# A change to a kernel

A Trainium2 kernel in raw Bass. Each change is traced through the code before it is run; then its result is given, and at the end why.

## The inputs

From the reference program:

~~~python
D_MODEL = 1024
BATCH = 1
SEQ = 1024
DEPTH = 1
D_MIX = D_MODEL
ROPE_THETA = 500000.0
Q_BLOCK = 128
NSA_HEADS = 8
NSA_KV_GROUPS = 2
NSA_HPG = NSA_HEADS // NSA_KV_GROUPS
NSA_HEAD_DIM = 64
NSA_ROPE_DIM = NSA_HEAD_DIM // 4
CMP_BLOCK = 32
CMP_STRIDE = 16
CMP_HIDDEN = 4 * NSA_HEAD_DIM
SLC_BLOCK = 64
SLC_TOPK = 16
WINDOW = 512
FORCE_SCORE = 1e9
MLA_HEADS = 8
MLA_NOPE_DIM = 64
MLA_ROPE_DIM = 32
MLA_V_DIM = 64
MLA_Q_RANK = 384
MLA_KV_RANK = 256
D_FF = 2816
ALPHA = (2.0 * DEPTH) ** 0.25
BETA = (8.0 * DEPTH) ** -0.25
N_MOD = 9
EPS = 1e-5
NSA_Q = NSA_HEADS * NSA_HEAD_DIM
NSA_KV = NSA_KV_GROUPS * NSA_HEAD_DIM
NSA_GATE = 3 * NSA_HEADS
IN_SIZES = [NSA_Q] + [NSA_KV] * 6 + [NSA_GATE, MLA_Q_RANK, MLA_KV_RANK, MLA_ROPE_DIM]
D_IN = sum(IN_SIZES)
kernel_name = "hymba_nsa_mla_macaron_deepnorm_adaln"
_drawn_inputs = setup_inputs
def setup_inputs(seed: int = 0) -> dict:
    key = jax.random.key(seed)
    ks = jax.random.split(key, 24)
    n = lambda k, shape, s: jax.random.normal(k, shape, jnp.float32) * s
    L = DEPTH
    return {
        "x": n(ks[0], (BATCH, SEQ, D_MODEL), 1.0),
        "c": n(ks[1], (BATCH, D_MODEL), 1.0),
        "w_ada": n(ks[2], (L, D_MODEL, N_MOD * D_MODEL), 0.25 * D_MODEL ** -0.5),
        "b_ada": n(ks[3], (L, N_MOD * D_MODEL), 0.01),
        "ln_g": 1.0 + n(ks[4], (L, 3, D_MODEL), 0.02),
        "ln_b": n(ks[5], (L, 3, D_MODEL), 0.02),
        "ffn1_wg": n(ks[6], (L, D_MODEL, D_FF), D_MODEL ** -0.5),
        "ffn1_wu": n(ks[7], (L, D_MODEL, D_FF), D_MODEL ** -0.5),
        "ffn1_wd": n(ks[8], (L, D_FF, D_MODEL), BETA * D_FF ** -0.5),
        "w_in": n(ks[9], (L, D_MODEL, D_IN), D_MODEL ** -0.5),
        "cmp_k_pos": n(ks[10], (L, CMP_BLOCK, NSA_HEAD_DIM), 0.02),
        "cmp_k_w1": n(ks[11], (L, CMP_BLOCK * NSA_HEAD_DIM, CMP_HIDDEN), (CMP_BLOCK * NSA_HEAD_DIM) ** -0.5),
        "cmp_k_w2": n(ks[12], (L, CMP_HIDDEN, NSA_HEAD_DIM), CMP_HIDDEN ** -0.5),
        "cmp_v_pos": n(ks[13], (L, CMP_BLOCK, NSA_HEAD_DIM), 0.02),
        "cmp_v_w1": n(ks[14], (L, CMP_BLOCK * NSA_HEAD_DIM, CMP_HIDDEN), (CMP_BLOCK * NSA_HEAD_DIM) ** -0.5),
        "cmp_v_w2": n(ks[15], (L, CMP_HIDDEN, NSA_HEAD_DIM), CMP_HIDDEN ** -0.5),
        "mla_q_norm": 1.0 + n(ks[16], (L, MLA_Q_RANK), 0.02),
        "mla_kv_norm": 1.0 + n(ks[17], (L, MLA_KV_RANK), 0.02),
        "mla_w_uq": n(ks[18], (L, MLA_Q_RANK, MLA_HEADS * (MLA_NOPE_DIM + MLA_ROPE_DIM)), MLA_Q_RANK ** -0.5),
        "mla_w_ukv": n(ks[19], (L, MLA_KV_RANK, MLA_HEADS * (MLA_NOPE_DIM + MLA_V_DIM)), MLA_KV_RANK ** -0.5),
        "w_out": n(ks[20], (L, D_MIX, D_MODEL), BETA * D_MIX ** -0.5),
        "ffn2_wg": n(ks[21], (L, D_MODEL, D_FF), D_MODEL ** -0.5),
        "ffn2_wu": n(ks[22], (L, D_MODEL, D_FF), D_MODEL ** -0.5),
        "ffn2_wd": n(ks[23], (L, D_FF, D_MODEL), BETA * D_FF ** -0.5),
    }
def setup_inputs(seed=0):
    import zlib
    import numpy as np
    out = dict(_drawn_inputs(seed))
    spreads = {}
    factors = {'b_ada': 7.767,
     'cmp_k_pos': 50.813,
     'cmp_k_w1': 3.713,
     'cmp_k_w2': 3.694,
     'cmp_v_pos': 64.0,
     'mla_q_norm': 8.0,
     'mla_kv_norm': 8.0}
    for name, (base, spread) in spreads.items():
        noise = np.random.default_rng([zlib.crc32(name.encode()), seed]).standard_normal(out[name].shape)
        drawn = base * np.exp(spread * noise) if base else spread * noise
        out[name] = __import__('jax').numpy.asarray(drawn.astype(out[name].dtype))
    for name, factor in factors.items():
        out[name] = (out[name] * factor).astype(out[name].dtype)
    return out
~~~

## The kernel

This version passes the check below. Parts that the changes do not touch are left out, as marked.

~~~python
from contextlib import ExitStack
import concourse.bass as bass
from concourse import mybir
F32 = mybir.dt.float32
F32R = mybir.dt.float32r
ALU = mybir.AluOpType
ACT = mybir.ActivationFunctionType
AX = mybir.AxisListType.X
P = 128
HALF = 512
T = 1024
D = 1024
# ... lines 13 to 21 left out
HD = 64
HEADS = 8
GROUPS = 2
HPG = HEADS // GROUPS
# ... lines 26 to 31 left out
COL_CQ = COL_GATE + N_GATE
# ... lines 33 to 38 left out
MD = HD + ROPE_M
COL_QM = HEADS * HD
LATENT_OUT = [COL_CQ + HALF] + [COL_QM + c * P for c in range(HEADS // 2 - 1)]
NSA_SCALE = HD ** -0.5
# ... lines 43 to 45 left out
CMP_PAD = 64
CMP_STRIDE = 16
CMP_BLOCK = 32
CMP_PAIRS = CMP_BLOCK // 2
CMP_HIDDEN = 4 * HD
WINDOW_BLOCKS = 4
# ... lines 52 to 55 left out
    def __init__(self, nc, stage, side="left"):
        self.nc, self.stage, self.side, self.stack, self.sems = nc, stage, side, ExitStack(), []
# ... lines 58 to 63 left out
    def sb(self, name, shape, dt=F32):
        return self.stack.enter_context(self.nc.sbuf_tensor(f"{self.stage}_{name}", shape, dt, side=self.side))
# ... lines 66 to 73 left out
    for at, n in enumerate(vectors):
# ... lines 75 to 77 left out
class Turn:
# ... lines 79 to 83 left out
        self.turned, self.placed, self.lo_done = s.sem("turned"), s.sem("placed"), s.sem("lo_done")
# ... lines 85 to 97 left out
    def act(self, act, m):
        tiles, hi, lo, scale, shift = self.units[m]
# ... lines 100 to 113 left out
    def dve(self, dve, m):
        tiles, hi, lo, scale, shift = self.units[m]
# ... lines 116 to 154 left out
class Normalise:
# ... lines 156 to 160 left out
        self.rstd = s.sb(name + "rstd", [P, TT])
# ... lines 162 to 180 left out
    def invert(self, dve, i):
# ... lines 182 to 184 left out
        dve.scalar_tensor_tensor(out=self.minus_mean[:, i:i + 1], in0=self.mv[:, i, 0:1], scalar=-1.0,
                                 in1=self.rstd[:, i:i + 1], op0=ALU.mult, op1=ALU.mult).then_inc(self.factored, 1)
# ... lines 187 to 195 left out
    def normalise(self, act, i):
        act.wait_ge(self.factored, i + 1)
        x = self.x_sb[:, i, :]
        act.activation(x, x, ACT.Identity, scale=self.rstd[:, i:i + 1], bias=self.minus_mean[:, i:i + 1]).then_inc(self.normed, 1)
# ... lines 200 to 214 left out
RING, SLOTS, LANES = 5, 7, 4
# ... lines 216 to 230 left out
    return sum(32 if step_of(at)[0] in (P1, P4, P2) else 16 for at in range(q % SLOTS, q + 1, SLOTS))
# ... lines 232 to 286 left out
class SplitFfn:
    def __init__(self, nc, s, stage, wg, wu, wd, h_dram, ident, plan):
# ... lines 289 to 328 left out
        self.placed, self.turned = s.sem("placed"), s.sem("turned")
# ... lines 330 to 353 left out
        last = 0
        for (g, w), at in SLOT.items():
# ... lines 356 to 376 left out
    def store_hidden(self, sp, f):
        if f:
            sp.wait_ge(self.h_out, 32 * f)
        places = ((1, self.u3[:, f % 2, :]), (0, self.c12[:, :]))
        for half, place in places if f > 1 else places[::-1]:
            sp.wait_ge(self.h_made, half_made(f, half))
            sp.dma_start(self.h_dram[f, :, half * HALF:(half + 1) * HALF], place).then_inc(self.h_out, 16)
# ... lines 384 to 392 left out
    def round_weight(self, act, f, w):
# ... lines 394 to 397 left out
        act.activation(self.b_hi[w][:, :], self.block_of(w), ACT.Copy).then_inc(self.rounded, 1)
    def round_plain(self, act, f, w):
# ... lines 400 to 403 left out
        act.activation(self.b_hi[slot][:, :], self.block_of(w), ACT.Copy).then_inc(self.rounded, 1)
# ... lines 405 to 413 left out
    def turn(self, pe, x, uf, m):
        at, k = divmod(m, KC)
# ... lines 416 to 421 left out
        last.then_inc(self.turned, 1)
    def place(self, act, uf, m, scale, shift):
        at, k = divmod(m, KC)
        blk = self.plan.quarters[at]
        c = blk % 2 * KC + k
        act.wait_ge(self.turned, m + 1)
# ... lines 428 to 440 left out
    def round_blend(self, act, uf, name, k):
# ... lines 442 to 444 left out
        act.activation(self.a_hi[name][:, k, :], self.blend_place(uf, name, k), ACT.Copy).then_inc(self.a_rounded[name], 1)
# ... lines 446 to 473 left out
        a, _, bank, joins = next(p for p in PRODUCTS if p[1] == w)
# ... lines 475 to 501 left out
        bank, a, slot = 4 * f + PLACE[what], f"a{t + 1}{d + 1}", SLOT[f, w]
# ... lines 503 to 516 left out
    def keep_p1(self, act, f):
# ... lines 518 to 520 left out
        act.activation(self.u2[:, :], self.banks[:, 4 * (f % 2), :], ACT.Copy).then_inc(self.copied, 1)
    def mix(self, dve, f, n):
        bank = self.banks[:, 4 * (f % 2) + (1, 2, 3, 2, 3)[n], :]
        u2, u3 = self.u2[:, :], self.u3[:, f % 2, :]
        out, base = ((u2, u2), (u3, u2), (u3, u3), (self.c21[:, :], u2), (self.c12[:, :], u2))[n]
# ... lines 526 to 538 left out
        if n == 4:
            dve.scalar_tensor_tensor(out=out, in0=base, scalar=-1.0, in1=bank, op0=ALU.mult, op1=ALU.subtract).then_inc(self.mixed, 1)
        else:
            dve.tensor_tensor(out, base, bank, ALU.add).then_inc(self.mixed, 1)
# ... lines 543 to 565 left out
        bank = self.banks[:, 4 * f + PLACE[f"u{t}"], :]
# ... lines 567 to 597 left out
    def fill(self, sp, n):
# ... lines 599 to 605 left out
        if p in (P1, P5, P4, P2):
            f, row = {P1: (0, 0), P5: (1, 1), P4: (1, 1), P2: (1, 0)}[p]
            sp.wait_ge(self.h_out, 32 * (2 * j + f + 1))
            sp.dma_start(h, self.hidden_at(2 * j + f, row)).then_inc(done, 16)
# ... lines 610 to 626 left out
    def add_hidden(self, pool, p, j):
# ... lines 628 to 635 left out
        f, row = {P6: (0, 0), P3: (1, 0)}[p]
        pool.wait_ge(self.h_out, 32 * (2 * j + f + 1))
        pool.dma_start(self.pair[:, j, 0:HALF], self.hidden_at(2 * j + f, row), accum_op=ALU.add).then_inc(done, 16)
# ... lines 639 to 678 left out
    def round_step(self, act, n):
# ... lines 680 to 688 left out
        for part in parts_of(n):
            act.activation(self.d_hi[n % RING][:, part], self.operand(n, part), ACT.Copy).then_inc(self.d_rounded, 1)
    def split_step(self, dve, n):
        m, parts = n % RING, parts_of(n)
        for at, part in enumerate(parts):
            dve.wait_ge(self.d_rounded, cut_no(n) - len(parts) + at + 1)
# ... lines 695 to 708 left out
    def multiply(self, pe, n, i):
        p, j = STEP[n]
        hi, lo = self.d_hi[n % RING], self.d_lo[n % RING]
        rows = slice(i * P, (i + 1) * P)
        for at, (h, w) in enumerate(((hi, hi), (hi, lo), (lo, hi))):
# ... lines 714 to 734 left out
    def step_over(self, eng, n):
# ... lines 736 to 738 left out
        else:
            eng.wait_ge(self.stepped, sum(at < PAIRS - 1 for _, at in STEP[:n + 1]))
    def keep(self, act, n):
        for at, p in COPIES:
# ... lines 743 to 746 left out
            for i in range(4):
                act.wait_ge(self.y_done, 4 * p + i + 1)
                act.activation((self.p1, self.p7, self.p5)[p][:, i, :], self.banks[:, 4 * QUAD[p] + i, :], ACT.Copy).then_inc(self.kept, 1)
# ... lines 750 to 756 left out
        bank = self.banks[:, 4 * QUAD[p] + i, :]
# ... lines 758 to 804 left out
def feed_forward_first(nc, c, w_ada, b_ada, ln_g, ln_b, x, rope_table, weights, h_dram, ident, ones, table, shift, scale, silu_c,
# ... lines 806 to 816 left out
    sums = [ffn.banks[:, at, 0:EARLY * KC] for at in (0, ByColumns.late_ring[0])]
# ... lines 818 to 825 left out
    columns = ffn.banks[:, 0, 0:2 * DC].rearrange("p (v c) -> p v c", v=2)
# ... lines 827 to 835 left out
        for at, rows in ((0, ln_g[0].rearrange("n (c p) -> (n c) p", p=P)), (3 * DC, ln_b[0].rearrange("n (c p) -> (n c) p", p=P)),
                         (6 * DC, b_ada[:, 0:EARLY * D].rearrange("l (n p) -> (l n) p", p=P))):
# ... lines 838 to 903 left out
    def _(act):
# ... lines 905 to 907 left out
        act.activation(cols[:, :], ps[:, 0:8 * DC], ACT.Copy).then_inc(cols_out, 1)
# ... lines 909 to 959 left out
        for n in range(1, STEPS):
            ffn.round_step(act, n)
            ffn.keep(act, n)
            if GROW_FROM <= n < GROW_FROM + TT:
                i = n - GROW_FROM
                act.wait_ge(ffn.x_back[i], 16)
                act.activation(x_sb[:, i, :], x_sb[:, i, :], ACT.Copy, scale=ALPHA).then_inc(ffn.grown, 1)
# ... lines 967 to 978 left out
    def _(dve):
        def weigh_early(h, k):
            dve.wait_ge(w_in[h][k], 16)
            part = early_part[:, h, :, :]
            if k == 0:
                dve.tensor_scalar(part, early_w[:, h, k, :, :], silu_c[:, k:k + 1], None, ALU.mult).then_inc(early, 1)
# ... lines 985 to 1147 left out
def feed_forward_last(nc, weights, h_dram, x_rows, gate_dram, norm_rows, ident, x_early, x_sb, uf, gate, h_raw, rest, n, norm_cols, shift,
# ... lines 1149 to 1152 left out
    s.sb("base", [P, 32])
# ... lines 1154 to 1170 left out
    def _(sp):
# ... lines 1172 to 1179 left out
        for f in range(1, FC):
            if f + 1 < FC:
                ffn.load_next(sp, f)
            if f == 2:
                ffn.blended(sp)
                sp.dma_start(gate[:, :], gate_dram.to_broadcast([P, D])).then_inc(ffn.gate_in, 16)
                for rows, place in zip(norm_rows, (g_row, b_row)):
                    sp.dma_start(place[:, :], rows.to_broadcast([P, D])).then_inc(ffn.rows_in, 16)
# ... lines 1188 to 1203 left out
        for n in range(LAG, STEPS):
# ... lines 1205 to 1214 left out
            if n == ROWS_AT:
                for row, place in zip(out_rows[1], (g_row, b_row)):
                    sp.dma_start(place[:, :], row.to_broadcast([P, D])).then_inc(out_in, 16)
# ... lines 1218 to 1260 left out
    def _(act):
# ... lines 1262 to 1311 left out
        for f in range(2, FC):
# ... lines 1313 to 1324 left out
            if f == FETCH_AT[0] - 1:
                act.wait_ge(ffn.rows_in, 32)
                for row in (g_row, b_row):
                    act.activation(row[:, :], row[:, :], ACT.Copy, scale=ALPHA).then_inc(rows_scaled, 1)
# ... lines 1329 to 1335 left out
        for i in range(TT // 2, TT):
            final.root(act, i)
            if i < SHARED:
                act.wait_ge(centred, i - TT // 2 + 1)
                act.wait_ge(final.inverted, i + 1)
                act.activation(x_sb[:, i, :], x_sb[:, i, :], ACT.Copy, scale=final.rstd[:, i:i + 1]).then_inc(final.normed, 1)
    @block.vector
    def _(dve):
# ... lines 1344 to 1354 left out
        dve.tensor_tensor(gain[:, :], norm_cols[:, 0, n, :], scale, ALU.mult).then_inc(folded, 1)
        dve.tensor_tensor(offset[:, :], norm_cols[:, 1, n, :], scale, ALU.mult).then_inc(offset_scaled, 1)
# ... lines 1357 to 1442 left out
        for i in range(TT // 2, TT):
# ... lines 1444 to 1454 left out
            dve.reciprocal(final.rstd[:, i:i + 1], final.std[:, i:i + 1]).then_inc(final.inverted, 1)
# ... lines 1456 to 1487 left out
class Chunks:
    SLOTS = 4
    def __init__(self, s, w_dram, width, gate_dram=None, begun=False, places=None):
        self.width, self.gate_dram, self.begun, self.places = width, gate_dram, begun, places
# ... lines 1492 to 1509 left out
    def ahead(self, sp):
# ... lines 1511 to 1514 left out
def project_in(nc, stage, chunks, blocks, x_sb, n_norm, norm_cols, shift, scale, ident, ones, part_late, gate_dram, shifts, scales,
# ... lines 1516 to 1518 left out
    with Scope(nc, stage) as s:
        hi, lo, hi_ready, split = chunks.hi, chunks.lo, chunks.hi_ready, chunks.split
        masks = Masks(s, *masks_of)
# ... lines 1522 to 1536 left out
        def place(which, n, c):
# ... lines 1538 to 1581 left out
        def _(act):
            def make_hi(n, c):
# ... lines 1584 to 1587 left out
                act.activation(place(0, n, c), raw[:, k, :], ACT.Copy).then_inc(hi_ready, 1)
            def take(n, tiles):
                for i in tiles:
                    act.wait_ge(row_done, n * TT + i + 1)
                    act.activation(out[:, i, bass.ds(n * width, width)], acc[:, i, 0:width], ACT.Copy).then_inc(taken, 1)
            act.wait_ge(folded, 2)
            for kind, m in opening:
# ... lines 1595 to 1598 left out
                if kind == "weight" and m == slots:
                    act.wait_ge(cols_summed, 1)
                    for v, part in enumerate((1.0, 0.5)):
                        act.activation(gate[:, v, :], cols[:, v, :], ACT.Copy, scale=part, bias=part).then_inc(gate_made, 1)
# ... lines 1603 to 1621 left out
        def _(dve):
            def make_lo(n, c):
                dve.wait_ge(hi_ready, n * DC + c + 1)
                dve.tensor_tensor(place(1, n, c), raw[:, c % slots, :], place(0, n, c).bitcast(F32), ALU.subtract).then_inc(split, 1)
            dve.tensor_tensor(gain[:, :], norm_cols[:, 0, n_norm, :], scale, ALU.mult).then_inc(folded, 1)
            dve.tensor_tensor(offset[:, :], norm_cols[:, 1, n_norm, :], scale, ALU.mult).then_inc(offset_scaled, 1)
# ... lines 1628 to 1636 left out
            dve.wait_ge(turn.turned, units)
# ... lines 1638 to 1699 left out
class ProjectOut:
# ... lines 1701 to 1708 left out
    def place(self, which, q):
# ... lines 1710 to 1721 left out
    def act(self, act):
        slots = Chunks.SLOTS
        for q in range(2 * DC):
            if q < DC:
                act.activation(self.u_hi[:, :, q, :].rearrange("p a (i n) -> p a i n", n=P),
                               self.u_raw[q].rearrange("p (a i) n -> p a i n", a=2), ACT.Copy).then_inc(self.u_hi_done, 1)
# ... lines 1728 to 1734 left out
            act.activation(self.place(0, q), self.chunks.raw[:, q % slots, :], ACT.Copy).then_inc(self.hi_ready, 1)
    def low(self, dve, q):
# ... lines 1737 to 1747 left out
        dve.tensor_tensor(self.place(1, q), raw, self.place(0, q).bitcast(F32), ALU.subtract).then_inc(self.split, 1)
    def take(self, dve, n, i):
        dve.wait_ge(self.row_done, n * TT + i + 1)
        at = self.out[:, i, n * HALF:(n + 1) * HALF]
# ... lines 1752 to 1785 left out
def rope_rows(eng, at, heads, half, cos, sin, tmp, ticks):
    sem, n = ticks
    x1, x2 = at[:, :, 0:half], at[:, :, half:2 * half]
    wide = lambda table: table.unsqueeze(1).to_broadcast([P, heads, half])
# ... lines 1790 to 1792 left out
    eng.tensor_tensor(a, x1, wide(cos), ALU.mult).then_inc(sem, 1)
    eng.tensor_tensor(b, x2, wide(sin), ALU.mult).then_inc(sem, 1)
    eng.tensor_tensor(c, x2, wide(cos), ALU.mult).then_inc(sem, 1)
    eng.tensor_tensor(d, x1, wide(sin), ALU.mult).then_inc(sem, 1)
# ... lines 1797 to 1818 left out
        at = h[:, i, self.col:self.col + self.heads * self.width].rearrange("p (h d) -> p h d", d=self.width)
        at = at[:, :, self.width - ROPE_M:self.width]
        self.ticks = rope_rows(eng, at, self.heads, half, cos, sin, self.tmp, self.ticks)
def sparse_inputs(nc, stage, h, table, gates, ident, pos, w1_sb, w_in, w2, k_hi, k_lo, v, kc_hi, kc_lo, vc, rstd):
    with Scope(nc, stage) as s:
        x2 = s.sb("x2", [P, 2, GROUPS, HALF])
        blocks = s.sb("blocks", [P, 2, CMP_PAIRS, GROUPS, CMP_PAD])
# ... lines 1826 to 1829 left out
        sums = s.sb("sums", [P, 2, TT])
# ... lines 1831 to 1838 left out
        turned, moved_act, moved_dve = s.sem("turned"), s.sem("moved_act"), s.sem("moved_dve")
# ... lines 1840 to 1847 left out
        keys = [(br, half) for br in range(2) for half in range(2)]
# ... lines 1849 to 1865 left out
        def _(pe):
            def turn(n):
# ... lines 1868 to 1876 left out
                t.then_inc(turned, 1)
# ... lines 1878 to 1903 left out
        def _(pool):
            pool.memset(blocks[:, :, :, :, N_CMP:CMP_PAD], 0.0).then_inc(padded, 1)
# ... lines 1906 to 1908 left out
        def _(act):
            for n in (0, 2):
                act.wait_ge(turned, n + 1)
                move(act, n, lambda to, at: act.activation(to, at, ACT.Copy)).then_inc(moved_act, 1)
            for n, (br, half) in enumerate(keys):
                act.wait_ge(turned, len(tokens) + n + 1)
                for g in range(GROUPS):
                    for place in range(2):
                        act.activation(k_hi[place * HD:(place + 1) * HD, br, g, half * HALF:(half + 1) * HALF],
                                       tp[g * HD:(g + 1) * HD, n % 4, :], ACT.Copy).then_inc(hi_done, 1)
            for br in range(2):
                for g in range(GROUPS):
                    rows = h[:, :, col_v[br] + g * HD:col_v[br] + (g + 1) * HD]
                    act.activation(v[:, br, g, :, 0:HD], rows, ACT.Copy).then_inc(v_hi_done, 1)
# ... lines 1923 to 1932 left out
            for n, (col, rank) in enumerate(LATENTS):
                act.activation(root[:, n, :], sums[:, n, :], ACT.Sqrt, scale=1.0 / rank, bias=eps[:, 0:1]).then_inc(rooted, 1)
# ... lines 1935 to 1938 left out
            act.activation(kc_hi[:, :, :], kc_ps[:, :, :], ACT.Copy).then_inc(c_hi_done, 1)
            act.wait_ge(out_done, 2)
            for twice in range(2):
                act.activation(vc[twice * CMP_PAD:(twice + 1) * CMP_PAD, :, 0:HD], vc_ps[0:CMP_PAD, :, :], ACT.Copy).then_inc(c_hi_done, 1)
            act.activation(gates[:, :, :], h[:, :, COL_GATE:COL_GATE + N_GATE], ACT.Exp, scale=-1.0).then_inc(gate_exped, 1)
        @block.vector
        def _(dve):
            dve.memset(eps[:, :], EPS).then_inc(eps_set, 1)
            for kv in range(2):
                n = 2 * kv + 1
                dve.wait_ge(turned, n + 1)
# ... lines 1950 to 1982 left out
        self.ident, self.ident_r, self.causal, self.window, self.compressed = ident, ident_r, causal, window, compressed
# ... lines 1984 to 1994 left out
        last = m[:, 2 * P:self.width].rearrange("p (i n) -> p i n", n=CMP_PAD)
# ... lines 1996 to 2004 left out
class LatentWeights:
# ... lines 2006 to 2012 left out
    def ahead(self, sp):
# ... lines 2014 to 2016 left out
        with self.nc.allow_non_contiguous_dma(reason="two norms' gains, one column each chunk"):
            for place, row in ((self.gain[:, 0:q_chunks], self.q_norm), (self.gain[:, q_chunks:], self.kv_norm)):
                sp.dma_start(place, row[0].rearrange("(c p) -> p c", p=P)).then_inc(self.gain_in, 16)
class LatentInputs:
# ... lines 2021 to 2029 left out
            s.sb("base", [P, 192])
# ... lines 2031 to 2057 left out
    def pool(self, pool):
        for n, (raw, hi, lo, c, landed) in enumerate(self.chunks):
            pool.wait_ge(self.hi_ready, n + 1)
            pool.tensor_tensor(lo[:, c, :], raw[:, c, :], hi[:, c, :].bitcast(F32), ALU.subtract).then_inc(self.split, 1)
    def weight(self, act, n):
        raw, hi, lo, c, landed = self.chunks[n]
        act.wait_ge(landed, 16)
        act.activation(hi[:, c, :], raw[:, c, :], ACT.Copy).then_inc(self.hi_ready, 1)
# ... lines 2066 to 2069 left out
    def values_act(self, act):
        for kind, n in self.order:
# ... lines 2072 to 2075 left out
            else:
                act.wait_ge(self.v_done, n + 1)
                act.activation(self.v[:, :, n, 0:HD], self.values(n), ACT.Copy).then_inc(self.v_hi_done, 1)
    def queries_act(self, act, i):
        for n in (2 * i, 2 * i + 1):
# ... lines 2081 to 2083 left out
            act.activation(at, self.q_banks[n % 3][:, 0:self.half_q], ACT.Copy, scale=MLA_SCALE).then_inc(self.q_taken, 1)
# ... lines 2085 to 2118 left out
            for c in range(self.q_chunks):
                for m, (a, w) in enumerate(((self.q_hi, self.uq_hi), (self.q_hi, self.uq_lo), (self.q_lo, self.uq_hi))):
                    last = pe.matmul(self.q_banks[n % 3][:, 0:self.half_q], a[:, c, i * P:(i + 1) * P],
                                     w[:, c, e * self.half_q:(e + 1) * self.half_q], start=(c == 0 and m == 0),
                                     stop=(c == self.q_chunks - 1 and m == 2))
            last.then_inc(self.q_done, 1)
BANKS = 3
# ... lines 2126 to 2133 stand in the diff
        self.widths = widths
        self.mask_of = mask_of
        self.value_of = value_of
        self.group, self.opens, self.closes = group, opens, closes
        self.gate = gate
        self.before = before
        self.terms = terms
        self.stage_price = stage_price
        self.one_block = max(widths) < P
        self.together = 4 if max(widths) <= T // 4 else 2 if max(widths) <= T // 2 else 1
        self.room = room
    def columns(self, row, width=None):
        at = row % self.together * (self.keys if self.one_block else T // self.together)
        return slice(at, at + (self.widths[row] if width is None else width))
    def parts(self, row):
        w = self.widths[row]
        if self.halved(row):
            return [(0, w // 2, 0), (w // 2, w, HALF)]
# ... lines 2152 to 2158 stand in the diff
        return bank[:, self.columns(row)]
    def kept(self, row, rows):
# ... lines 2161 to 2166 stand in the diff
    kind, n, k = step
    if kind == "stage":
        return u.stage_price if isinstance(k, int) or k[0] == "k" else 4 * matmul_price(P)
    if kind == "score":
        wide = [c1 - c0 for r in range(k, k + u.together) for c0, c1, at in u.parts(r)]
# ... lines 2172 to 2178 stand in the diff
    return cols // P * matmul_price(P)
def act_price(u, step):
    kind, n, k = step
    if kind == "score":
        return sum(u.widths[k:k + u.together]) * 0.84 + 232 * u.together
    if kind == "stage":
        return 780 if isinstance(k, int) or k[0] == "r" else 477
    return (4 - u.first_row(u.blocks[k])) * P * 0.83 + 52 if kind == "turn" else 530
def dve_price(u, step):
    kind, n, k = step
    if kind == "score":
        ops = 1 if min(u.widths) == max(u.widths) else u.together
# ... lines 2191 to 2196 left out
def pool_price(u, step):
    kind, n, k = step
    own = 145 + (4 - u.first_row(u.blocks[k])) * u.keys * 1.67
# ... lines 2200 to 2202 left out
def plan(units, copies, first, slack):
    scoring, turning, applying, factors, weighing, folding = [], [], [], [], [], []
    for n, u in enumerate(units):
        at = len(scoring) - 1 if n else 0
# ... lines 2207 to 2214 left out
    scores = [x for x in scoring if x[0] == "score"]
# ... lines 2216 to 2220 left out
    before = lambda n: max((m for m in range(n) if units[m].room is units[n].room), default=None)
# ... lines 2222 to 2226 left out
    place = {e: [0] * len(streams[e]) for e in order}
# ... lines 2228 to 2264 left out
        for engine in order:
# ... lines 2266 to 2279 left out
        engine, (start, _, i, x) = choice
# ... lines 2281 to 2289 left out
class Attend:
    def __init__(self, nc, stage, units, staging, folding, ident, ident_r, copies, first, slack, ahead=None, beside=None, behind=None):
        self.units, self.staging, self.folding, self.ident, self.ident_r, self.copies = units, staging, folding, ident, ident_r, copies
        self.ahead, self.beside, self.behind = ahead, beside, behind
# ... lines 2294 to 2308 left out
        with Scope(nc, stage) as s:
            self.turned_hi = s.sb("turned_hi", [P, copies, HALF], F32R)
            self.turned_lo = s.sb("turned_lo", [P, copies, HALF], F32R)
            self.other = s.sb("other", [P, HALF])
            self.sums = s.sb("sums", [P, SUMS, 4])
# ... lines 2314 to 2316 left out
            self.scores = s.ps("scores", [P, 2, T])
            self.ring = s.ps("ring", [P, BANKS, HALF])
            self.out_ps = s.ps("out_ps", [P, HALF])
            self.scored, self.maxed, self.exped, self.guarded = s.sem("scored"), s.sem("maxed"), s.sem("exped"), s.sem("guarded")
# ... lines 2321 to 2331 left out
    def seam(self, engine):
        last = self.units[-1].group
        return next(m for m, (kind, n, k) in enumerate(self.order[engine])
                    if kind in ("apply", "fold") and self.units[n].group == last)
    def turned_by(self, engine):
        return max(m for m, x in enumerate(self.order[engine]) if x[0] == "turn") + 1
    def pe(self, pe, first=0, end=None):
        for step in self.steps[first:end]:
# ... lines 2340 to 2345 left out
                self.staging.pe(pe, k, bank).then_inc(self.ring_full, 1)
            elif kind == "score":
                m = self.score_no[step]
                pe.wait_ge(self.ring_free, self.staged_for[step] + 1)
                if m >= 2:
                    pe.wait_ge(self.exped, m - 1)
                if u.one_block:
# ... lines 2353 to 2358 stand in the diff
                            for r in range(pair, pair + 2):
                                q, key = u.key_of(r, 0, u.widths[r])[p]
                                last = pe.matmul(self.scores[:, m % 2, u.columns(r)], q, key, start=(p == 0 and r == pair), stop=(p == 1 and r == pair + 1))
                            if p == 0:
                                both = self.scores[:, m % 2, pair * T // 4:(pair + 2) * T // 4].rearrange("p (r c) -> p r c", r=2)
                                for at, mask in u.mask_of(pair):
                                    pe.matmul(both[:, :, at:at + u.keys], self.ident_r[:, :],
                                              mask.unsqueeze(1).to_broadcast([P, 2, u.keys]), start=False, stop=False)
                    last.then_inc(self.scored, 1)
                    continue
                for r in range(k, k + u.together):
                    for c0, c1, place in u.parts(r):
# ... lines 2371 to 2379 left out
                last.then_inc(self.scored, 1)
            elif kind == "turn":
# ... lines 2382 to 2384 left out
                for r in range(first, 4):
                    last = pe.transpose(bank[0:u.keys, r * P:(r + 1) * P],
                                        u.room[:, r, k * u.keys:(k + 1) * u.keys], self.ident[:, :])
                last.then_inc(self.ring_full, 1)
            elif kind == "apply":
                j = self.turn_no[("turn", n, k)]
                cols = slice(u.first_row(u.blocks[k]) * P, HALF)
                pe.wait_ge(self.ring_free, self.free_no[("turn", n, k)] + 1)
                if k == 0 and u.opens and u.group:
                    pe.wait_ge(self.folded, u.group)
                start, stop = u.opens and k == 0, u.closes and k == len(u.blocks) - 1
                if u.one_block:
                    last = pe.matmul(self.out_ps[:, :], u.value_of(0), self.turned_hi[:, j % self.copies, :], start=start, stop=stop)
                else:
# ... lines 2399 to 2404 stand in the diff
            u = self.units[n]
            bank = self.bank_of(step)
            if kind == "stage":
                act.wait_ge(self.ring_full, self.ring_no[step] + 1)
                self.staging.act(act, k, bank).then_inc(self.hi_done, 1)
            elif kind == "score":
                m = self.score_no[step]
                act.wait_ge(self.maxed, m + 1)
                for r in range(k, k + u.together):
                    made = act.activation(u.kept(r, u.room), u.seen(r, self.scores[:, m % 2, :]), ACT.Exp,
                                          bias=self.neg_max[:, n % SUMS, r:r + 1], accum_out=self.sums[:, n % SUMS, r:r + 1])
                made.then_inc(self.exped, 1)
            elif kind == "turn":
# ... lines 2418 to 2422 left out
                act.activation(self.turned_hi[0:u.keys, j % self.copies, cols], bank[0:u.keys, cols], ACT.Copy).then_inc(self.hi_done, 1)
            elif kind == "fold":
                act.wait_ge(self.applied, self.turn_no["turn", n, len(u.blocks) - 1] + 1)
                self.folding.act(act, u.group, self.out_ps, self.other).then_inc(self.moved, 1)
    def dve(self, dve, first=0, end=None):
        for step in self.order["dve"][first:end]:
# ... lines 2429 to 2434 left out
            elif kind == "score":
                m = self.score_no[step]
                dve.wait_ge(self.scored, m + 1)
# ... lines 2438 to 2453 left out
            elif kind == "turn":
# ... lines 2455 to 2457 left out
                low = self.turned_hi[u.keys:P, j % self.copies, cols] if u.one_block else self.turned_lo[:, j % self.copies, cols]
# ... lines 2459 to 2470 left out
            elif kind == "fold":
                dve.wait_ge(self.moved, u.group + 1)
                self.folding.dve(dve, u.group, self.out_ps, self.other).then_inc(self.folded, 1)
    def pool(self, pool):
        for step in self.order["pool"]:
            kind, n, k = step
            u = self.units[n]
            pool.wait_ge(self.factored, n + 1)
            top = u.first_row(u.blocks[k])
            at = u.room[:, top:4, k * u.keys:(k + 1) * u.keys]
            by = self.factor[:, n % SUMS, top:4].unsqueeze(2).to_broadcast([P, 4 - top, u.keys])
            pool.tensor_tensor(at, at, by, ALU.mult).then_inc(self.weighed, 1)
            if self.beside is not None and k == len(u.blocks) - 1:
                self.beside(pool, n)
def sparse_attention(nc, stage, h, k_hi, k_lo, v, kc_hi, kc_lo, vc, gates, ident, ident_r, causal, window, compressed,
# ... lines 2486 to 2497 stand in the diff
                    col = COL_Q + (g * HPG + 2 * pair) * HD
# ... lines 2499 to 2509 stand in the diff
        def unit(g, i, branch):
            gate = gates[:, i, g * HPG * 3 + (1, 2, 0)[branch]:(g + 1) * HPG * 3:3]
            at = (g * TT + i) % 2
            if branch == 2:
                blocks, keys, base = [0], CMP_PAD, 0
                kh, kl = kc_hi[:, g, :], kc_lo[:, g, :]
                mask = [(0, compressed[:, i, :])]
                value = lambda j: vc[:, g, :]
            else:
                blocks = list(range(max(0, i - WINDOW_BLOCKS) if branch == 1 else 0, i + 1))
                keys, base = P, blocks[0] * P
                kh, kl = k_hi[:, branch, g, :], k_lo[:, branch, g, :]
                mask = [((len(blocks) - 1) * P, causal[:, :])]
                if branch == 1 and i >= WINDOW_BLOCKS:
                    mask.append((0, window[:, :]))
# ... lines 2525 to 2533 stand in the diff
                col, rank = LATENTS[which]
                at = h[:, i, col:col + rank]
                pool.tensor_scalar(at, at, rstd[:, which, i:i + 1], None, ALU.mult)
        class Folding:
            def halves(self, group, out_ps):
                rows = out_ps[:, :].rearrange("p (c odd q) -> p c odd q", c=2, odd=2)
                for odd in range(2):
                    own, far = slice(odd * HD, (odd + 1) * HD), slice((1 - odd) * HD, (2 - odd) * HD)
                    yield own, rows[own, :, odd, :], rows[far, :, odd, :]
            def act(self, act, group, out_ps, other):
                for own, here, there in self.halves(group, out_ps):
                    last = act.activation(other[own, 0:2 * P].rearrange("p (c q) -> p c q", c=2), there, ACT.Copy)
# ... lines 2546 to 2552 left out
        tiles = list(range(3, TT)) + [2, 1, 0]
# ... lines 2554 to 2556 left out
        rooms = {}
# ... lines 2558 to 2566 left out
def latent_attention(nc, stage, h, k_hi, k_lo, q_hi, q_lo, kv_hi, kv_lo, ukv_hi, ukv_lo, v, ident, ident_r, causal, inputs, behind):
    with Scope(nc, stage) as s:
        exps = {m: s.sb(f"exps{m}", [P, 4, T]) for m in (1, 3)}
        class Staging:
# ... lines 2571 to 2588 left out
            def places(self, what, side):
                if what[0] == "q":
                    _, head, half = what
                    return [(side[0:MD, :], q_hi[0:MD, half, :], q_lo[0:MD, half, :])]
                cols = slice(what[-1] * HALF, (what[-1] + 1) * HALF)
                if what[0] == "k":
                    b = what[1] % 2
                    return [(side[0:HD, :], k_hi[0:HD, b, cols], k_lo[0:HD, b, cols])]
                return [(side[HD:MD, :], k_hi[HD:MD, b, cols], k_lo[HD:MD, b, cols]) for b in range(2)]
# ... lines 2598 to 2605 left out
        def unit(head, half):
            blocks = list(range(4 * half + 4))
            b = head % 2
            def key_of(r, c0, w):
                rows = slice(r * P, (r + 1) * P)
                hi, lo = q_hi[0:MD, half, rows], q_lo[0:MD, half, rows]
                return [(hi, k_hi[0:MD, b, c0:c0 + w]), (hi, k_lo[0:MD, b, c0:c0 + w]), (lo, k_hi[0:MD, b, c0:c0 + w])]
# ... lines 2613 to 2615 left out
            widths = [(4 * half + r + 1) * P for r in range(4)]
# ... lines 2617 to 2619 left out
        class Folding:
            def act(self, act, group, out_ps, other):
                head = group // 2
                own, far = slice(head % 2 * HD, (head % 2 + 1) * HD), slice((1 - head % 2) * HD, (2 - head % 2) * HD)
                return act.activation(other[own, :], out_ps[far, :], ACT.Copy)
            def dve(self, dve, group, out_ps, other):
                head, half = divmod(group, 2)
                own, col = slice(head % 2 * HD, (head % 2 + 1) * HD), LATENT_OUT[head // 2]
# ... lines 2628 to 2630 left out
        rooms = [h[:, 2 * m:2 * m + 4, COL_CQ:COL_CQ + HALF] if m % 2 == 0 else exps[m] for m in range(4)]
# ... lines 2632 to 2634 left out
def heads_together(nc, stage, nsa, inputs, mla):
    kv, q_tiles = len(inputs.kv_units), TT // 2
    with Scope(nc, stage) as s:
# ... lines 2638 to 2643 left out
        def _(pe):
            seam = nsa.seam("pe")
# ... lines 2646 to 2658 left out
            inputs.queries_pe(pe, 5)
            mla.pe(pe, 3, 4)
            inputs.queries_pe(pe, 6)
            mla.pe(pe, 4, 6)
            inputs.queries_pe(pe, 7)
            pe.wait_ge(inputs.q_taken, 2 * TT)
            mla.pe(pe, 6)
        @block.scalar
        def _(act):
            turned, seam = nsa.turned_by("act"), nsa.seam("act")
            nsa.act(act, 0, turned)
            inputs.over_keys(act)
            nsa.act(act, turned, seam)
            for m in range(2):
                inputs.turn.act(act, m)
            nsa.act(act, seam)
            for m in range(2, kv):
                inputs.turn.act(act, m)
            inputs.values_act(act)
# ... lines 2678 to 2689 left out
        def _(dve):
            seam = nsa.seam("dve")
# ... lines 2692 to 2718 left out
def layer(nc, x, c, w_ada, b_ada, ln_g, ln_b, ffn1_wg, ffn1_wu, ffn1_wd, w_in, cmp_k_pos, cmp_k_w1, cmp_k_w2,
# ... lines 2720 to 2727 left out
    with Scope(nc, "all") as a, Scope(nc, "far", side="right") as far:
        a.sb("base", [P, 32])
# ... lines 2730 to 2733 left out
        scale = far.sb("scale", [P, 3, DC])
# ... lines 2735 to 2738 left out
        with ExitStack() as h_alive:
            with Scope(nc, "cmp_w", side="right") as early:
                cmp_w1 = early.sb("w1", [P, 2, CMP_PAIRS, CMP_HIDDEN])
            with Scope(nc, "mix_in", side="right") as r:
# ... lines 2743 to 2745 left out
                        early_part = e.sb("part", [P, 2, EARLY, HALF])
# ... lines 2747 to 2750 left out
                        ada = w.sb("rows", [P, 2, D])
# ... lines 2752 to 2762 left out
                ident_r = m.sb("ident_r", [P, P], F32R)
                causal = m.sb("causal", [P, P], F32R)
                window = m.sb("window", [P, P], F32R)
                compressed = m.sb("compressed", [P, TT, CMP_PAD], F32R)
# ... lines 2767 to 2780 left out
            with Scope(nc, "sparse") as b:
                k_hi = b.sb("k_hi", [P, 2, GROUPS, T], F32R)
                k_lo = b.sb("k_lo", [P, 2, GROUPS, T], F32R)
# ... lines 2784 to 2787 left out
                rstd = b.sb("rstd", [P, 2, TT])
                b.sb("base", [P, 48])
                with Scope(nc, "cmp_w_kept", side="right") as kept:
                    kept.sb("w1", [P, 2, CMP_PAIRS, CMP_HIDDEN])
                    sparse_inputs(nc, "sparse_in", h, table, gates, ident, (cmp_k_pos, cmp_v_pos), cmp_w1, cmp_in,
                                  (cmp_k_w2, cmp_v_w2), k_hi, k_lo, v, kc_hi, kc_lo, vc, rstd)
                latent_in = Scope(nc, "latent_w", side="right")
                latent_in.__enter__()
                latent_weights = LatentWeights(nc, latent_in, mla_w_uq, mla_w_ukv, mla_q_norm, mla_kv_norm)
                nsa = sparse_attention(nc, "nsa", h, k_hi, k_lo, v, kc_hi, kc_lo, vc, gates, ident, ident_r, causal, window,
                                       compressed, rstd, latent_weights.ahead)
            with Scope(nc, "out_w") as early:
                early.sb("base", [P, 4 * T])
                out_raw, out_gate = early.sb("raw", [P, Chunks.SLOTS, HALF]), early.sb("gate", [P, D])
                hi_late = early.sb("hi_late", [P, Chunks.SLOTS, HALF], F32R)
            split = h_alive.enter_context(Scope(nc, "split"))
            kv_hi = split.sb("kv_hi", [P, 2, T], F32R)
            kv_lo = split.sb("kv_lo", [P, 2, T], F32R)
            ukv_hi = split.sb("ukv_hi", [P, 2, HEADS * P], F32R)
            ukv_lo = split.sb("ukv_lo", [P, 2, HEADS * P], F32R)
            slots_of = lambda at: at[:, :, :].rearrange("p a (b n) -> p (a b) n", n=HALF)
            places = (out_raw, out_gate, slots_of(kv_hi), slots_of(kv_lo))
            chunks = Chunks(split, w_out[0], HALF, gate_dram[0:1, :], places=places)
# ... lines 2811 to 2821 left out
                    q_heads = [t.sb(f"q_{x}", [P, 2, HALF], F32R) for x in ("hi", "lo")]
# ... lines 2823 to 2843 left out
def rope_rows_table():
    import numpy as np
    parts = []
# ... lines 2847 to 2851 left out
    return np.concatenate(parts, axis=1).astype(np.float32)
# ... lines 2853 to 2864 left out
~~~

## The check

Each version is built for the chip and then run in the instruction-level simulator with its race detector on. The run must end, and the outputs must be finite and agree with the reference within bounds. A version can fail by a data race, a semaphore race, a deadlock, NaN or inf, wrong values, a read of memory that it has not written, or a refusal by the build. The simulator fills memory that was never written with NaN and refuses most reads of bytes that still belong to an earlier tile.

## Change 1, to the kernel above

~~~diff
--- before.py
+++ after.py
@@ -2126,8 +2126,9 @@
 SUMS = 8
 class Unit:
     def __init__(self, blocks, keys, first_row, key_of, widths, mask_of, value_of, group, opens, closes, gate, before, terms,
-                 stage_price, room):
+                 stage_price, room, own_half=None):
         self.blocks = blocks
+        self.own_half = own_half
         self.keys = keys
         self.first_row = first_row
         self.key_of = key_of
@@ -2152,7 +2153,7 @@
         at = self.columns(row).start
         return [(c0, min(c0 + HALF, w), at + c0) for c0 in range(0, w, HALF)]
     def halved(self, row):
-        return HALF < self.widths[row] <= HALF + P
+        return HALF < self.widths[row] <= (T if self.own_half else HALF + P)
     def seen(self, row, bank):
         if self.halved(row):
             return bank.rearrange("p (b c) -> p b c", c=HALF)[:, :, 0:self.widths[row] // 2]
@@ -2161,6 +2162,7 @@
         if self.halved(row):
             return rows[:, row, 0:self.widths[row]].rearrange("p (b c) -> p b c", b=2)
         return rows[:, row, 0:self.widths[row]]
+TILE_SWITCH = 60
 def matmul_price(width):
     return max(110, width * 5 / 12 + 13)
 def pe_price(u, step):
@@ -2172,7 +2174,9 @@
         masks = 1 if u.one_block else sum(len(u.mask_of(r)) for r in range(k, k + u.together))
         if u.together == 4 and not u.one_block:
             masks = masks // 2
-        return u.terms * sum(matmul_price(w) for w in wide) + masks * matmul_price(4 * u.keys if u.one_block else P)
+        if u.own_half:
+            pairs = wide if u.together == 1 else [w for w in wide]
+            return sum(matmul_price(w) for w in wide) + sum(matmul_price(w) for w in wide[::2]) + TILE_SWITCH + masks * matmul_price(4 * u.keys if u.one_block else P)
     cols = (4 - u.first_row(u.blocks[k])) * P
     if kind == "apply":
         return (1 if u.one_block else 2) * matmul_price(cols)
@@ -2353,6 +2357,24 @@
                     mask = u.mask_of(k)[0][1].unsqueeze(1).to_broadcast([P, 4, u.keys])
                     pe.matmul(self.scores[:, m % 2, 0:4 * u.keys].rearrange("p (r c) -> p r c", r=4), self.ident_r[:, :], mask,
                               start=True, stop=False)
+                if u.own_half is not None:
+                    rows = range(k, k + u.together)
+                    for r in rows:
+                        for c0, c1, place in u.parts(r):
+                            (q, key), low = u.key_of(r, c0, c1 - c0)
+                            pe.matmul(self.scores[:, m % 2, place:place + c1 - c0], q, key,
+                                      start=u.together < 4 or r % 2 == 0, stop=False)
+                            for at, mask in u.mask_of(r):
+                                if c0 <= at < c1:
+                                    pe.matmul(self.scores[:, m % 2, place + at - c0:place + at - c0 + u.keys], self.ident_r[:, :], mask,
+                                              start=False, stop=False)
+                    for r, part in self.low_order(u, rows):
+                        c0, c1, place = u.parts(r)[part]
+                        q, key = u.own_half(r, c0, c1 - c0, part)
+                        last = pe.matmul(self.scores[:, m % 2, place:place + c1 - c0], q, key, start=False,
+                                         stop=u.together < 4 or r in (1, 2))
+                    last.then_inc(self.scored, 1)
+                    continue
                 if u.together == 4 and not u.one_block:
                     for pair in range(0, 4, 2):
                         for p in range(2):
@@ -2399,6 +2421,10 @@
                     pe.matmul(self.out_ps[:, cols], u.value_of(u.blocks[k]), self.turned_hi[:, j % self.copies, cols], start=start, stop=False)
                     last = pe.matmul(self.out_ps[:, cols], u.value_of(u.blocks[k]), self.turned_lo[:, j % self.copies, cols], start=False, stop=stop)
                 last.then_inc(self.applied, 1)
+    def low_order(self, u, rows):
+        if u.together == 1:
+            return [(rows[0], 0), (rows[0], 1)]
+        return [(r, 0) for r in ((rows[0], rows[1]) if u.together == 2 else (0, 3, 1, 2))]
     def act(self, act, first=0, end=None):
         for step in self.order["act"][first:end]:
             kind, n, k = step
@@ -2486,12 +2512,13 @@
                      rstd, ahead):
     with Scope(nc, stage) as s:
         q = s.sb("q", [P, 2, HPG, P], F32R)
+        twin = s.sb("twin", [P, 2, HPG, P], F32R)
         class Staging:
             def places(self, t, side):
                 for odd in range(2):
                     own, other = slice(odd * HD, (odd + 1) * HD), slice((1 - odd) * HD, (2 - odd) * HD)
                     rows = side[own, 0:2 * P].rearrange("p (a n) -> p a n", a=2)
-                    yield rows, q[own, t % 2, odd::2, :], q[other, t % 2, odd::2, :]
+                    yield rows, q[own, t % 2, odd::2, :], q[other, t % 2, odd::2, :], twin[other, t % 2, odd::2, :]
             def pe(self, pe, t, side):
                 g, i = divmod(t, TT)
                 for pair in range(2):
@@ -2499,11 +2526,12 @@
                     last = pe.transpose(side[:, pair * P:(pair + 1) * P], h[:, i, col:col + P], ident[:, :])
                 return last
             def act(self, act, t, side):
-                for rows, hi, lo in self.places(t, side):
+                for rows, hi, lo, again in self.places(t, side):
+                    act.activation(again, rows, ACT.Copy, scale=NSA_SCALE)
                     last = act.activation(hi, rows, ACT.Copy, scale=NSA_SCALE)
                 return last
             def dve(self, dve, t, side):
-                for rows, hi, lo in self.places(t, side):
+                for rows, hi, lo, again in self.places(t, side):
                     last = dve.scalar_tensor_tensor(out=lo, in0=rows, scalar=NSA_SCALE, in1=hi.bitcast(F32),
                                                     op0=ALU.mult, op1=ALU.subtract)
                 return last
@@ -2525,9 +2553,14 @@
                 value = lambda j: v[:, branch, g, j, :]
             def key_of(r, c0, w):
                 return [(q[:, at, r, :], k[:, base + c0:base + c0 + w]) for k in (kh, kl)]
+            def low_keys(r, c0, w, part):
+                own = r % 2
+                tile = (own + part) % 2
+                rows = slice(tile * HD, (tile + 1) * HD)
+                return (q, twin)[part][rows, at, r, :], kl[rows, base + c0:base + c0 + w]
             return Unit(blocks, keys, lambda j: 0, key_of, [len(blocks) * keys] * 4, lambda r: mask, value,
                         g * TT + tiles.index(i), branch == 0, branch == 2, gate, [g * TT + i] if branch == 0 else [], 2, 220,
-                        rooms[branch, i, g])
+                        rooms[branch, i, g], None if branch == 2 else low_keys)
         def scale_latents(pool, n):
             if n < 2 * TT:
                 which, i = divmod(n, TT)
~~~

### Trace

1. The hunks in order.
 - `Unit` gains `own_half`.
 - `halved` now covers widths up to `T` when `own_half` is set. This moves score columns inside the two banks of `scores[:, m % 2, :]`.
 - `pe_price` gains a branch for `own_half` and loses its old unconditional return.
 - `Attend.pe` gets a scoring branch: full-height matmuls and masks, then 64-row matmuls, and one `scored` increment.
 - `low_order` lists those 64-row matmuls.
 - The sparse stage gains `twin`, [P, 2, HPG, P] F32R, 2·4·128·4 = 4096 bytes per partition. One more activation writes it.
 - `low_keys` is passed for branches 0 and 1 only.

2. Does every unit still get a price? With `own_half` None, a score falls through to `cols = (4 - u.first_row(u.blocks[k])) * P`. The compressed unit has `blocks = [0]` and k = 0, so the index is legal and the price becomes 4·110 = 440. A latent unit of half 0 has 4 blocks and k = 0 or 2. Half 1 has 8 blocks and k = 0 to 3. No index is out of range and a number is always returned. The price is wrong, but the build does not crash there.

3. Can a wrong price break the fixed slices `mla.pe(pe, 3, 4)` and `mla.pe(pe, 4, 6)`? They assume what the first six PE steps of the latent plan are. A turn needs exponentials and the Pool's `weighed`, so it comes late. Stages and scores are ready first. Cheaper scores move them no later, so the first six steps probably stay. The planner's selection lines are left out. Semaphore targets such as `ring_no` and `score_no` appear to be looked up per step, and the printed waits use them. No cycle shows.

4. Geometry of the widened `halved`. Sparse widths are 128·len(blocks).
 - For 640, 768, 896 and 1024 the parts are 320, 384, 448 and 512 columns at places 0 and 512. Each is at most one bank.
 - The causal mask for 768 starts at 640, inside the second part (384 to 768), and goes to 512 + 640 − 384 = 768 up to 896. That matches part columns 256 to 384.
 - For 640 it starts at 512 and goes to 704 up to 832.
 - For 1024 it starts at 896 and goes to 896 up to 1024.
 - The window mask exists only at width 640, at 0 to 128, inside the first part.
 
 No mask straddles a cut. `seen` reads `[:, :, 0:w // 2]` and `kept` splits with b = 2, so the exponentials land in key order. The max code is partly left out. It already had a halved unit at 640.

5. Flags.
 - `together` = 1: each part opens its own bank with start true, and each low matmul closes with stop true.
 - `together` = 2: row r sits at r % 2 · 512, one bank each, so the same holds.
 - `together` = 4: rows sit at 0, 256, 512 and 768. Row 0 starts and clears bank 0. Row 1 has start false and finds its column bits clear, so it overwrites. Row 2 starts bank 1 and row 3 overwrites. Masks follow their own row's product and add. The last low write in bank 0 is row 1 and in bank 1 row 2, which is `r in (1, 2)`.
 
 As the Trainium skill's PSUM page says, `first_mm` clears bits and not data; row 1 has start false and clears neither, so row 0's sum survives row 1.

6. Operands of the low matmul. Staging writes hi of head r into `q[own]` with own = r % 2 and lo into `q[other]`; `twin[other]` gets hi again. `low_keys` takes part 0 from q at rows `own` and part 1 from `twin` at rows `1 - own`. For r = 1, part 1: tile = 0, twin rows 0 to 63, odd heads, written when odd = 1. The indices match, and `at` = (g·TT + i) % 2 equals `t % 2`. Is `kl` valid in both halves? Its writer is left out, but the earlier product needed hi·k_lo on rows 0 to 63 for even heads and 64 to 127 for odd ones, with the same `kl`, so both halves hold it. Only lo·lo is lost, which is a second-order rounding term. The stationary operand is [64, 128] and the moving one [64, w], both starting at partition 0 or 64, which are row tile positions.

7. Is `twin` ordered? ACT issues again, hi, again, hi, and the last increments `hi_done`. ScalarE is a strict FIFO queue, and the first hi write already depends on that last increment. PE scores wait on `ring_free` at `staged_for + 1`, which follows DVE's part of the stage. For overwriting slot t % 2, ACT waits on `ring_full` from PE's stage transpose. PE matmuls complete in program order, so earlier readers are done provided that transpose stands after them. `q` needs exactly that placement, and twin's readers are a subset of q's units.

8. Do different row tiles write one bank at once? The skill's PSUM page warns that this raises a collision.
 - `together` = 1: part 0 writes bank 0 from one tile, part 1 bank 1 from the other.
 - `together` = 2: row 0 and row 1 likewise use different banks.
 - `together` = 4, order 0, 3, 1, 2: (tile 0, bank 0), (tile 1, bank 1), (tile 1, bank 0), (tile 0, bank 1). Row 1 shares bank 0 with row 0 but must follow row 3 on tile 1. Row 3 has the same width as row 0, starts after it and completes after it. Row 2 follows row 1 in start order, after row 3 has left bank 1.
 
 Adjacent full-height matmuls occupy both tiles. The next score step uses the other pair of banks. The remaining doubt is whether a checker wants more than this chain.

9. Semaphores. One `last.then_inc(self.scored, 1)` then `continue` keeps one increment per score step. `last` is the final low matmul, and in-order completion covers the rest.

10. Space and placement. `twin` adds 4096 bytes while `h`, `k_hi`, `k_lo`, `v`, rooms and latent weights are live. The total cannot be formed because several sizes are left out. It also moves whatever is allocated after it in that scope by 4 KiB. `heads_together` runs latent inputs beside the tail of this stage in reused space. `kv_hi` to `ukv_lo` take 32 KiB, the size of `k_hi` plus `k_lo`, and so stay below the moved tiles. Tiles placed higher are not printed, so an unordered overlap is possible but not shown.

11. Weighing. No certain fault was found. The riskiest new access is the row-tiled write into a shared bank at `together` = 4, closed by `(0, 3, 1, 2)` with ordered completion. Next come the 4 KiB shift under the latent overlap, which would show as a race, and a space refusal. The forecast is a pass with moderate confidence.

Verdict before the run: it passes the check (chance of passing: 60 in 100).

### Result

The version failed with a data race.

~~~text
PsumBankConflict: PSUM bank conflict (core 0): PE WRITE(nsaa_scores) and the earlier PE WRITE(nsaa_scores) both use PSUM bank 0, partitions 0-31, and nothing orders them: the earlier instruction is PE instruction #4512 and engine PE is only synchronized with PE instructions through #4480. PSUM collision: two Tensor Engine matmuls from different row tiles (stationary operands at SBUF partitions 0 and 64, tiling mode 64x128) write the same PSUM bank quadrant (partitions 0-127 and 0-127) without ordering. The PE array runs different row tiles of one tiling mode concurrently; on trn2 this is NRT error 1004 (PSUM_COLLISION) at 4 or more fp32 columns per matmul and silently wrong sums at 1-2 columns.
Prior Instruction I-10230 :  PE Matmult out=[dt.float32@nsaa_scores_set:[[2048, 128], [1, 256]]] in=[dt.float32r@sparse_k_lo_set:[[4096, 64], [1, 256]], dt.float32r@nsa_q_set+512:[[1024, 64], [1, 128]]] start_tensor_calc=False stop_tensor_calc=False tile_size=(64, 128) tile_position=(0, 0) 
Current Instruction I-10232 :  PE Matmult out=[dt.float32@nsaa_scores_set+256:[[2048, 128], [1, 256]]] in=[dt.float32r@sparse_k_lo_set+262144:[[4096, 64], [1, 256]], dt.float32r@nsa_q_set+66176:[[1024, 64], [1, 128]]] start_tensor_calc=False stop_tensor_calc=True tile_size=(64, 128) tile_position=(64, 0) 
~~~

## Trying a fix

The message names two low products of one four-row step on bank 0. I-10230 writes 256 columns at offset 0 from tile (0, 0): row 0. I-10232 writes at +256 from tile (64, 0): row 1, since its `q` offset 66176 is 64·1024 + 512 + 128. `low_order` gives 0, 3, 1, 2, and `own_half` with part 0 takes tile `r % 2`, so both tiles write bank 0, and likewise bank 1 through rows 3 and 2. Step 8 relied on completion order, but PE is synchronized only through #4480 and tiles run concurrently. The `own_half` call set this off. A repair must give each bank one row tile. `twin` already holds each head's other half, so choosing the part by bank does this without a wait; the one- and two-row steps already separate their banks.

~~~diff
--- before.py
+++ after.py
@@ -2371,5 +2371,5 @@
                     for r, part in self.low_order(u, rows):
                         c0, c1, place = u.parts(r)[part]
-                        q, key = u.own_half(r, c0, c1 - c0, part)
+                        q, key = u.own_half(r, c0, c1 - c0, (r + r // 2) % 2 if u.together == 4 else part)
                         last = pe.matmul(self.scores[:, m % 2, place:place + c1 - c0], q, key, start=False,
                                          stop=u.together < 4 or r in (1, 2))
~~~

Parts 0, 1, 1, 0 for rows 0 to 3 give tiles 0, 0, 1, 1, so bank 0 sees only tile 0 and bank 1 only tile 1. The order 0, 3, 1, 2 and its stop flags still close each bank last. No count or byte changes, and `twin` is already read this way in one-row steps. Remaining risks were hidden behind this stop: the 4096 bytes of `twin` under reused space, and the latent plan made from the fallen-through price. Chance of passing: 77 in 100.

The patched version failed with a data race.

~~~text
RaceCondition: Single-core race (core 0)
WRITE(latent_in_u) without proper synchronization with prior op WRITE(nsaa_other) which is Activation instruction #964, but this WRITE is only synchronized with Activation instructions through #962.
Prior Instruction I-14124 : ACT Activation wait:S[nsaa_applied]>=145 out=[dt.float32@nsaa_other_set:[[512, 64], [1, 256]]] in=[dt.float32@nsaa_out_ps_set+32768:[[512, 64], [256, 2], [1, 128]], 0, 1, 0] func=ActivationFunctionType.Copy 
Current Instruction I-14135 : ACT Activation wait:S[latent_in_turned]>=1 out=[dt.float32@latent_in_u_set:[[2048, 128], [1, 512]]] in=[dt.float32@latent_in_tp_set:[[1024, 128], [1, 512]], 0, dt.float32@latent_w_gain_set+3:[[5, 128], [1, 1]], 0] func=ActivationFunctionType.Copy  update:S[latent_in_placed]++1
~~~

### A second try, on top of the first

The first fault is gone: the run no longer stops on the score bank, and another one that it hid shows. ACT wrote `nsaa_other` at #964 waiting for 145 of 148 turns, so group 14 folded; `latent_in_u` then takes the same bytes, with order known only to #962. Group 15 still folds through `other`, so a wait cannot cure it: the bytes must be apart. The 4096 bytes of `twin`, allocated on the left before the `nsaa` tiles, likely moved `other` onto `latent_in_u`. A repair can restore the old left addresses; a right-hand scope for `twin` does so within the same total, whichever side `latent_in_u` stands on. The same diff also dropped the price of units without `own_half` (step 2), which `mla.pe(pe, 3, 4)` leans on; it is put back.

~~~diff
--- before.py
+++ after.py
@@ -2178,4 +2178,5 @@
             pairs = wide if u.together == 1 else [w for w in wide]
             return sum(matmul_price(w) for w in wide) + sum(matmul_price(w) for w in wide[::2]) + TILE_SWITCH + masks * matmul_price(4 * u.keys if u.one_block else P)
+        return u.terms * sum(matmul_price(w) for w in wide) + masks * matmul_price(4 * u.keys if u.one_block else P)
     cols = (4 - u.first_row(u.blocks[k])) * P
     if kind == "apply":
@@ -2511,7 +2512,7 @@
 def sparse_attention(nc, stage, h, k_hi, k_lo, v, kc_hi, kc_lo, vc, gates, ident, ident_r, causal, window, compressed,
                      rstd, ahead):
-    with Scope(nc, stage) as s:
+    with Scope(nc, stage) as s, Scope(nc, "nsa_twin", side="right") as far:
         q = s.sb("q", [P, 2, HPG, P], F32R)
-        twin = s.sb("twin", [P, 2, HPG, P], F32R)
+        twin = far.sb("twin", [P, 2, HPG, P], F32R)
         class Staging:
             def places(self, t, side):
~~~

Left tiles return to their old addresses, which ran without this race. The total of the sparse stage is unchanged and was accepted by the build. `twin` may lie under latent tiles, but ACT begins `over_keys` only after its last turn, and so after the last score product that reads `twin`. The risks are a latent write from another engine that lacks this order, a left-out tile on the right side, and the plan moved by the restored price. Chance of passing: 70 in 100.

The patched version passed the check.

The run confirms one row tile per bank and a harmless place for `twin`. Both faults are gone, with the 64-row products and the interleaved stages kept; the patched version was not run on a chip. The layout was guessed from left-out lines, and the restored price was not tested alone, so the run does not separate its effect from that of moving `twin`. "must give each bank one row tile" is too strong: a real wait serves. "the bytes must be apart" is too strong as well: one wait is not enough in the present order, but the `latent_in_u` writes, and the DVE turns that read them, could move behind the last fold and wait for it.

## Why change 1 failed

The deciding rule is on the Trainium skill's PSUM page and in the message: different row tiles of one mode may not access one bank quadrant together, disjoint columns included, and software must order them. Before the change every score matmul of these units was full-height, so no two row tiles shared a bank.

The second fault has its own rule: tiles of two stages that run interleaved need separate bytes, or a wait (within one engine also an explicit drain) after the last use. Queue order on ACT is not such a wait. That the left-hand addresses kept `other` clear of `latent_in_u` before `twin` is inferred, since no address is printed; the pass with `twin` moved to the right agrees with it.

The row-tile hazard is real on trn2. Whether this sequence would collide is unclear: row 3 delays row 1 by about a matmul, which is likely spacing but no stated guarantee.

The trace in hindsight. Step 8 went wrong. It found the shared bank and the warning, then closed with "Row 3 has the same width as row 0, starts after it and completes after it." In-order completion says only that row 3 ends after row 0. Row 1 needed to start after row 0 had ended. Equal widths are a timing argument, not a wait. The same gap covers row 2 after row 3 in bank 1.

The step wrote the "remaining doubt" down without following it, and step 11 called the access closed by `(0, 3, 1, 2)`, which repeats the error.

Step 10 named the right second risk, a 4 KiB shift and an unordered overlap, but covered only `kv_hi` to `ukv_lo`. Step 11 ranked it next, and the second run bore it out. Step 5's flag arithmetic holds, but it does not address concurrent writes.

To carry over. When a change splits matmuls into row tiles, list tile and bank for every pair with no wait between them that shows the earlier one ended; two tiles of one mode on one bank quadrant need such a wait or an explicit drain, or separate banks, since issue order, in-order completion or a matmul of that mode placed between them does not order their writes. When it also adds a tile, check which later tiles its bytes move and what runs beside them.
